# Compressed-attention branch regrouped by KV group: PSUM bank assignment of the scores and the index order of everything downstream

A Trainium2 kernel in raw Bass, reviewed for correctness before it was run.

## The reference

~~~python
import math
import jax, jax.numpy as jnp
from jax import lax
import numpy as np
D_MODEL = 1024
BATCH = 1
SEQ = 512
DEPTH = 1
HEAD_DIM = 64
N_HEADS = D_MODEL // HEAD_DIM
H_A = N_HEADS // 2
H_B = N_HEADS - H_A
G_B = 2
R_B = H_B // G_B
BLK_A = 256
TOPK_A = 3
QC_A = 32
CMP_LEN = 32
CMP_STRIDE = 16
CMP_HIDDEN = 256
SEL_BLK = 64
SEL_TOPK = 16
WINDOW = 512
QC_B = 64
N_BUCKETS = 32
MAX_DIST = 128
FFN_HIDDEN = ((8 * D_MODEL // 3 + 255) // 256) * 256
ADA_CHUNKS = 6
PAD_MULT = 256
W_IN_COLS = 3 * H_A * HEAD_DIM + H_B * HEAD_DIM + 6 * G_B * HEAD_DIM + 3 * H_B
NEG = -1e30
BIG = 1e9
EPS = 1e-6
kernel_name = 'hymba_moba_nsa_t5bias_adaln_swiglu'
def rmsnorm(x, g):
    xf = x.astype(jnp.float32)
    y = xf * lax.rsqrt(jnp.mean(xf * xf, axis=-1, keepdims=True) + EPS)
    return (y * g.astype(jnp.float32)).astype(x.dtype)
def t5_bucket(dist):
    max_exact = N_BUCKETS // 2
    d = jnp.maximum(dist, 0)
    df = jnp.maximum(d, 1).astype(jnp.float32)
    large = max_exact + (jnp.log(df / max_exact) / math.log(MAX_DIST / max_exact)
                         * (N_BUCKETS - max_exact)).astype(jnp.int32)
    large = jnp.minimum(large, N_BUCKETS - 1)
    return jnp.where(d < max_exact, d, large)
def masked_softmax(logits, mask):
    z = jnp.where(mask, logits.astype(jnp.float32), NEG)
    p = jax.nn.softmax(z, axis=-1)
    return jnp.where(mask, p, 0.0)
def moba_attention(q, k, v, tab):
    B, H, Sp, D = q.shape
    nb = Sp // BLK_A
    n_sel = max(1, min(TOPK_A, nb - 1))
    scale = D ** -0.5
    kb = k.reshape(B, H, nb, BLK_A, D)
    vb = v.reshape(B, H, nb, BLK_A, D)
    kmean = jnp.mean(kb.astype(jnp.float32), axis=3)
    bi = jnp.arange(B)[:, None, None, None]
    hi = jnp.arange(H)[None, :, None, None]
    blk_ids = jnp.arange(nb)
    offs = jnp.arange(BLK_A)
    n_chunks = Sp // QC_A
    q_chunks = q.reshape(B, H, n_chunks, QC_A, D).transpose(2, 0, 1, 3, 4)
    def chunk(args):
        ci, qc = args
        pos_q = ci * QC_A + jnp.arange(QC_A)
        own = (ci * QC_A) // BLK_A
        s = jnp.einsum('bhqd,bhnd->bhqn', qc.astype(jnp.float32), kmean)
        s = jnp.where(blk_ids < own, s, -jnp.inf)
        top_s, top_i = lax.top_k(s, n_sel)
        sel_ok = jnp.isfinite(top_s)
        kg = kb[bi, hi, top_i]
        vg = vb[bi, hi, top_i]
        key_pos = top_i[..., None] * BLK_A + offs
        l_sel = jnp.einsum('bhqd,bhqnkd->bhqnk', qc, kg).astype(jnp.float32) * scale
        l_sel = l_sel + tab[hi[..., None], t5_bucket(pos_q[:, None, None] - key_pos)]
        l_sel = l_sel.reshape(B, H, QC_A, n_sel * BLK_A)
        m_sel = jnp.broadcast_to(sel_ok[..., None], (B, H, QC_A, n_sel, BLK_A)).reshape(B, H, QC_A, n_sel * BLK_A)
        k_own = lax.dynamic_slice_in_dim(k, own * BLK_A, BLK_A, axis=2)
        v_own = lax.dynamic_slice_in_dim(v, own * BLK_A, BLK_A, axis=2)
        own_pos = own * BLK_A + offs
        l_own = jnp.einsum('bhqd,bhkd->bhqk', qc, k_own).astype(jnp.float32) * scale
        l_own = l_own + tab[:, t5_bucket(pos_q[:, None] - own_pos[None, :])]
        m_own = jnp.broadcast_to(own_pos[None, :] <= pos_q[:, None], l_own.shape)
        p = masked_softmax(jnp.concatenate([l_sel, l_own], axis=-1),
                           jnp.concatenate([m_sel, m_own], axis=-1)).astype(v.dtype)
        p_sel, p_own = p[..., :n_sel * BLK_A], p[..., n_sel * BLK_A:]
        return (jnp.einsum('bhqk,bhqkd->bhqd', p_sel, vg.reshape(B, H, QC_A, n_sel * BLK_A, D))
                + jnp.einsum('bhqk,bhkd->bhqd', p_own, v_own))
    out = lax.map(chunk, (jnp.arange(n_chunks), q_chunks))
    return out.transpose(1, 0, 3, 2, 4).reshape(B, Sp, H * D)
def compress(kv, pe, w1, w2):
    B, G, Sp, D = kv.shape
    n_cmp = (Sp - CMP_LEN) // CMP_STRIDE + 1
    idx = jnp.arange(n_cmp)[:, None] * CMP_STRIDE + jnp.arange(CMP_LEN)[None, :]
    blocks = kv[:, :, idx] + pe
    hid = jax.nn.gelu(blocks.reshape(B, G, n_cmp, CMP_LEN * D) @ w1)
    return hid @ w2
def nsa_attention(q, k_cmp, v_cmp, k_sel, v_sel, k_win, v_win, gates, tab):
    B, G, R, Sp, D = q.shape
    scale = D ** -0.5
    n_cmp = k_cmp.shape[2]
    nb = Sp // SEL_BLK
    n_sel = min(SEL_TOPK, nb)
    cmp_end = jnp.arange(n_cmp) * CMP_STRIDE + CMP_LEN - 1
    cs = jnp.arange(n_cmp)[:, None] * CMP_STRIDE
    ss = jnp.arange(nb)[None, :] * SEL_BLK
    overlap = ((cs < ss + SEL_BLK) & (cs + CMP_LEN > ss)).astype(jnp.float32)
    ksb = k_sel.reshape(B, G, nb, SEL_BLK, D)
    vsb = v_sel.reshape(B, G, nb, SEL_BLK, D)
    k_win_p = jnp.pad(k_win, ((0, 0), (0, 0), (WINDOW, 0), (0, 0)))
    v_win_p = jnp.pad(v_win, ((0, 0), (0, 0), (WINDOW, 0), (0, 0)))
    bi = jnp.arange(B)[:, None, None, None]
    gi = jnp.arange(G)[None, :, None, None]
    hb = jnp.arange(H_B).reshape(1, G, R, 1, 1)
    blk_ids = jnp.arange(nb)
    offs = jnp.arange(SEL_BLK)
    win_offs = jnp.arange(WINDOW + QC_B)
    n_chunks = Sp // QC_B
    q_chunks = q.reshape(B, G, R, n_chunks, QC_B, D).transpose(3, 0, 1, 2, 4, 5)
    g_chunks = gates.reshape(B, G, R, n_chunks, QC_B, 3).transpose(3, 0, 1, 2, 4, 5)
    def chunk(args):
        ci, qc, gc = args
        pos_q = ci * QC_B + jnp.arange(QC_B)
        l_c = jnp.einsum('bgrqd,bgnd->bgrqn', qc, k_cmp).astype(jnp.float32) * scale
        p_c = masked_softmax(l_c, cmp_end[None, :] <= pos_q[:, None])
        o_c = jnp.einsum('bgrqn,bgnd->bgrqd', p_c.astype(v_cmp.dtype), v_cmp)
        imp = jnp.einsum('bgrqn,nj->bgqj', p_c, overlap)
        cur = pos_q // SEL_BLK
        ok = blk_ids[None, :] <= cur[:, None]
        forced = (blk_ids[None, :] == 0) | (blk_ids[None, :] == cur[:, None]) | (blk_ids[None, :] == cur[:, None] - 1)
        score = jnp.where(ok, jnp.where(forced, BIG, imp), -jnp.inf)
        top_s, top_i = lax.top_k(score, n_sel)
        sel_ok = jnp.isfinite(top_s)
        kg = ksb[bi, gi, top_i]
        vg = vsb[bi, gi, top_i]
        n_keys = n_sel * SEL_BLK
        key_pos = (top_i[..., None] * SEL_BLK + offs).reshape(B, G, QC_B, n_keys)
        l_s = jnp.einsum('bgrqd,bgqnkd->bgrqnk', qc, kg).reshape(B, G, R, QC_B, n_keys).astype(jnp.float32) * scale
        l_s = l_s + tab[hb, t5_bucket(pos_q[:, None] - key_pos)[:, :, None]]
        m_s = ((key_pos <= pos_q[:, None]) & jnp.repeat(sel_ok, SEL_BLK, axis=-1))[:, :, None]
        p_s = masked_softmax(l_s, m_s).astype(v_sel.dtype)
        o_s = jnp.einsum('bgrqk,bgqkd->bgrqd', p_s, vg.reshape(B, G, QC_B, n_keys, D))
        kw = lax.dynamic_slice_in_dim(k_win_p, ci * QC_B, WINDOW + QC_B, axis=2)
        vw = lax.dynamic_slice_in_dim(v_win_p, ci * QC_B, WINDOW + QC_B, axis=2)
        w_pos = ci * QC_B - WINDOW + win_offs
        dist = pos_q[:, None] - w_pos[None, :]
        m_w = (dist >= 0) & (dist < WINDOW) & (w_pos[None, :] >= 0)
        l_w = jnp.einsum('bgrqd,bgkd->bgrqk', qc, kw).astype(jnp.float32) * scale
        l_w = l_w + tab[:, t5_bucket(dist)].reshape(G, R, QC_B, WINDOW + QC_B)
        p_w = masked_softmax(l_w, m_w).astype(v_win.dtype)
        o_w = jnp.einsum('bgrqk,bgkd->bgrqd', p_w, vw)
        return gc[..., 0:1] * o_c + gc[..., 1:2] * o_s + gc[..., 2:3] * o_w
    out = lax.map(chunk, (jnp.arange(n_chunks), q_chunks, g_chunks))
    return out.transpose(1, 0, 4, 2, 3, 5).reshape(B, Sp, G * R * D)
def setup_inputs(seed: int = 0) -> dict:
    key = jax.random.key(seed)
    ks = jax.random.split(key, 24)
    L, D, DH = DEPTH, D_MODEL, HEAD_DIM
    def nrm(k, shape, s):
        return jax.random.normal(k, shape, jnp.float32) * s
    def gain(k, shape):
        return 1.0 + 0.05 * jax.random.normal(k, shape, jnp.float32)
    return {
        'x': nrm(ks[0], (BATCH, SEQ, D), 1.0),
        'c': nrm(ks[1], (BATCH, D), 1.0),
        'rel_bias': nrm(ks[2], (N_BUCKETS, N_HEADS), 0.5),
        'w_ada': nrm(ks[3], (L, D, ADA_CHUNKS * D), 0.5 * D ** -0.5),
        'b_ada': nrm(ks[4], (L, ADA_CHUNKS * D), 0.01),
        'g_mix': gain(ks[5], (L, D)),
        'w_in': nrm(ks[6], (L, D, W_IN_COLS), D ** -0.5),
        'q_norm_a': gain(ks[7], (L, DH)),
        'k_norm_a': gain(ks[8], (L, DH)),
        'q_norm_b': gain(ks[9], (L, DH)),
        'k_norm_cmp': gain(ks[10], (L, DH)),
        'k_norm_sel': gain(ks[11], (L, DH)),
        'k_norm_win': gain(ks[12], (L, DH)),
        'cmp_pe_k': nrm(ks[13], (L, CMP_LEN, DH), 0.5),
        'cmp_w1_k': nrm(ks[14], (L, CMP_LEN * DH, CMP_HIDDEN), (CMP_LEN * DH) ** -0.5),
        'cmp_w2_k': nrm(ks[15], (L, CMP_HIDDEN, DH), CMP_HIDDEN ** -0.5),
        'cmp_pe_v': nrm(ks[16], (L, CMP_LEN, DH), 0.5),
        'cmp_w1_v': nrm(ks[17], (L, CMP_LEN * DH, CMP_HIDDEN), (CMP_LEN * DH) ** -0.5),
        'cmp_w2_v': nrm(ks[18], (L, CMP_HIDDEN, DH), CMP_HIDDEN ** -0.5),
        'w_out': nrm(ks[19], (L, D, D), D ** -0.5),
        'g_ffn': gain(ks[20], (L, D)),
        'w_gu': nrm(ks[21], (L, D, 2 * FFN_HIDDEN), D ** -0.5),
        'w_down': nrm(ks[22], (L, FFN_HIDDEN, D), FFN_HIDDEN ** -0.5),
    }
def reference(x, c, rel_bias, w_ada, b_ada, g_mix, w_in, q_norm_a, k_norm_a, q_norm_b,
              k_norm_cmp, k_norm_sel, k_norm_win, cmp_pe_k, cmp_w1_k, cmp_w2_k,
              cmp_pe_v, cmp_w1_v, cmp_w2_v, w_out, g_ffn, w_gu, w_down):
    B, S, D = x.shape
    DH = HEAD_DIM
    Sp = -(-S // PAD_MULT) * PAD_MULT
    tab = rel_bias.T
    tab_a, tab_b = tab[:H_A], tab[H_A:]
    sizes = [H_A * DH] * 3 + [H_B * DH] + [G_B * DH] * 6 + [3 * H_B]
    split_at = [int(v) for v in np.cumsum(sizes)[:-1]]
    def heads_a(t):
        return t.reshape(B, Sp, H_A, DH).transpose(0, 2, 1, 3)
    def kv_heads(t):
        return t.reshape(B, Sp, G_B, DH).transpose(0, 2, 1, 3)
    for l in range(DEPTH):
        mod = jax.nn.silu(c) @ w_ada[l] + b_ada[l]
        sh_m, sc_m, gt_m, sh_f, sc_f, gt_f = jnp.split(mod, ADA_CHUNKS, axis=-1)
        h = rmsnorm(x, g_mix[l]) * (1.0 + sc_m[:, None]) + sh_m[:, None]
        h = jnp.pad(h, ((0, 0), (0, Sp - S), (0, 0)))
        proj = h @ w_in[l]
        qa, ka, va, qb, kc, vc, ksl, vsl, kwn, vwn, gl = jnp.split(proj, split_at, axis=-1)
        qa = rmsnorm(heads_a(qa), q_norm_a[l])
        ka = rmsnorm(heads_a(ka), k_norm_a[l])
        o_a = moba_attention(qa, ka, heads_a(va), tab_a)
        qb = rmsnorm(qb.reshape(B, Sp, G_B, R_B, DH).transpose(0, 2, 3, 1, 4), q_norm_b[l])
        k_cmp = rmsnorm(compress(kv_heads(kc), cmp_pe_k[l], cmp_w1_k[l], cmp_w2_k[l]), k_norm_cmp[l])
        v_cmp = compress(kv_heads(vc), cmp_pe_v[l], cmp_w1_v[l], cmp_w2_v[l])
        k_s = rmsnorm(kv_heads(ksl), k_norm_sel[l])
        k_w = rmsnorm(kv_heads(kwn), k_norm_win[l])
        gates = jax.nn.sigmoid(gl.reshape(B, Sp, G_B, R_B, 3).transpose(0, 2, 3, 1, 4))
        o_b = nsa_attention(qb, k_cmp, v_cmp, k_s, kv_heads(vsl), k_w, kv_heads(vwn), gates, tab_b)
        mix = jnp.concatenate([o_a, o_b], axis=-1)[:, :S]
        x = x + gt_m[:, None] * (mix @ w_out[l])
        h = rmsnorm(x, g_ffn[l]) * (1.0 + sc_f[:, None]) + sh_f[:, None]
        gate, up = jnp.split(h @ w_gu[l], 2, axis=-1)
        x = x + gt_f[:, None] * ((jax.nn.silu(gate) * up) @ w_down[l])
    return x
_drawn_inputs = setup_inputs
def setup_inputs(seed=0):
    import zlib
    import numpy as np
    out = dict(_drawn_inputs(seed))
    spreads = {}
    factors = {'rel_bias': 3.057,
     'b_ada': 5.937,
     'g_mix': 8.0,
     'q_norm_a': 8.0,
     'k_norm_a': 8.0,
     'q_norm_b': 8.0,
     'k_norm_cmp': 8.0,
     'k_norm_sel': 8.0,
     'k_norm_win': 8.0,
     'cmp_pe_k': 8.0,
     'cmp_w1_k': 3.113,
     'cmp_w2_k': 2.994,
     'g_ffn': 3.941}
    for name, (base, spread) in spreads.items():
        noise = np.random.default_rng([zlib.crc32(name.encode()), seed]).standard_normal(out[name].shape)
        drawn = base * np.exp(spread * noise) if base else spread * noise
        out[name] = __import__('jax').numpy.asarray(drawn.astype(out[name].dtype))
    for name, factor in factors.items():
        out[name] = (out[name] * factor).astype(out[name].dtype)
    return out
~~~

## The kernel before

This version failed with a data race:

~~~text
PsumBankConflict: PSUM bank conflict (core 0): PE WRITE(ps7) and the earlier PE WRITE(ps7) both use PSUM bank 7, partitions 0-31, and nothing orders them: the earlier instruction is PE instruction #699 and engine PE is only synchronized with PE instructions through #663. PSUM collision: two Tensor Engine matmuls from different row tiles (stationary operands at SBUF partitions 0 and 64, tiling mode 64x128) write the same PSUM bank quadrant (partitions 0-127 and 0-127) without ordering. The PE array runs different row tiles of one tiling mode concurrently; on trn2 this is NRT error 1004 (PSUM_COLLISION) at 4 or more fp32 columns per matmul and silently wrong sums at 1-2 columns. Order the two with a semaphore wait, or put them on different banks. (neuron-cc's scheduler fences such pairs, in a pass concourse does not run; Tile serializes the accesses to each PSUM bank.)
Prior Instruction I-2995 :  PE Matmult out=[dt.float32@ps7_set+96:[[512, 128], [1, 32]]] in=[dt.float32@kcT_set:[[32, 64], [1, 32]], dt.float32@QT_set+3456:[[4096, 64], [1, 128]]] start_tensor_calc=True stop_tensor_calc=True tile_size=(64, 128) tile_position=(0, 0) 
Current Instruction I-2996 :  PE Matmult out=[dt.float32@ps7_set+128:[[512, 128], [1, 32]]] in=[dt.float32@kcT_set+2048:[[32, 64], [1, 32]], dt.float32@QT_set+265216:[[4096, 64], [1, 128]]] start_tensor_calc=True stop_tensor_calc=True tile_size=(64, 128) tile_position=(64, 0) 
~~~

Parts that the change does not touch are left out, as marked.

~~~python
import math
from contextlib import ExitStack
import numpy as np
import concourse.bass as bass
from concourse import mybir
F32 = mybir.dt.float32
F32R = mybir.dt.float32r
ALU = mybir.AluOpType
ACT = mybir.ActivationFunctionType
AXX = mybir.AxisListType.X
P = 128
SEQ, D = 512, 1024
T = SEQ // P
KD = D // P
DH = 64
FFN = 2816
NF = FFN // P
NB_, MAX_DIST = 32, 128
EPS = 1e-6
NEG = -1e30
SCALE = DH ** -0.5
CL, CS = 32, 16
NCMP = (SEQ - CL) // CS + 1
NC = 32
U = 1024
W_T, W_QB, W_KV, W_QA, W_KA, W_VA = 0, 2, 6, 10, 14, 18
W_OUT, W_GU, W_DN = 22, 30, 30 + 2 * NF
N_W = W_DN + NF
N_EARLY = 16
C_C, C_BM, C_GM, C_GF, C_BF, C_GAIN, C_PE = 0, 8, 24, 32, 40, 64, 70
N_COLS = C_PE + 2 * CL // 2
G_QB, G_KSL, G_KWN, G_QA, G_KA, G_KCMP = range(6)
S_ID, S_ONE, S_MASK, S_VALID = 0, 128, 256, 384
BV = 640
def view(ap, dims, off=0):
    return bass.AP(ap.tensor, ap.offset + off, [list(ap.ap[0])] + dims)
def layer(nc, wst, ada_e, ada_l, xd, cols, shc, oneh, rel, brow, wgl, w1, w2, out):
    bvd = nc.dram_tensor("bias_by_distance", (16, BV), F32, kind="Internal").ap()
    x_v = xd.rearrange("b (t p) d -> p (b t) d", p=P)
    out_v = out.rearrange("b (t p) d -> p (b t) d", p=P)
    with ExitStack() as top:
        def sb(name, shape, dt=F32, ctx=top):
            return ctx.enter_context(nc.sbuf_tensor(name, shape, dt))
        def sem(name):
            return top.enter_context(nc.semaphore(name))
        ps = [top.enter_context(nc.psum_tensor(f"ps{i}", [P, 512], F32)) for i in range(8)]
# ... lines 47 to 61 left out
        G = sb("G", [P, 24, T])
# ... lines 63 to 68 left out
        QT = sb("QT", [P, 8, SEQ], F32, ca)
        KT = sb("KT", [P, 6, SEQ], F32, ca)
        VA = sb("VA", [P, T, 512], F32, ca)
        VB = sb("VB", [P, T, 256], F32, ca)
# ... lines 73 to 81 left out
        L = sb("L", [P, 4, SEQ], F32, ca)
        PTs = sb("PTs", [P, 4, SEQ], F32, ca)
        with ExitStack() as c:
            ring2 = sb("ring2", [P, 4, U], F32, c)
            sq = sb("sq", [P, 2, 512], F32, c)
            R = sb("R", [P, 2, CL // 2, 2, NC], F32, c)
# ... lines 88 to 101 left out
            gv = sb("gv", [P, 8, T], F32, c)
            cst = sb("cst", [P, 4, 32], F32, c)
            rel_s = sb("rel_s", [33, 16], F32, c)
            with ExitStack() as c2:
# ... lines 106 to 112 left out
            with ExitStack() as c2:
                cm = sb("cm", [P, 32, NC], F32, c2)
                PcT = sb("PcT", [P, 8, P], F32, c2)
        with ExitStack() as c:
            qs = sb("qs", [P, SEQ], F32, c)
            ks = sb("ks", [P, SEQ], F32, c)
            bias = sb("bias", [P, 2, SEQ], F32, c)
            tmpo = sb("tmpo", [P, 2, T, DH], F32, c)
            nmx = sb("nmx", [P, 8], F32, c)
            sums = sb("sums", [P, 8], F32, c)
# ... lines 123 to 154 left out
        s_glh, s_gll, s_glp, s_sig, s_gq = map(sem, "gl_hi gl_lo gl_psum gates_done gq_done".split())
        s_csc, s_cm, s_cex, s_cpt, s_cpte, s_pvc, s_mixc = map(
            sem, "cs_psum cm_done c_exp pcT_psum pcT_evac pvc_psum mixc_done".split())
        s_tp, s_tpev, s_vz = map(sem, "tp_psum tp_evac vbd_zero".split())
# ... lines 159 to 169 left out
        TP = ([("q", 4 + i) for i in range(4)] + [("gtm", 0), ("kb", 4), ("kb", 5), ("gtm", 1), ("col", 2)]
              + [("col", 3), ("col", 4)] + [("q", i) for i in range(4)] + [("vcmp", 0)]
              + [("col", 5), ("col", 6), ("col", 7)] + [("k", i) for i in range(4)])
        N_A = 4
        SLOT = [(w % 4) for w in range(N_W)]
# ... lines 175 to 177 left out
        def _(sp):
# ... lines 179 to 214 left out
            def stage(u, a, qi, ki):
                if u is not None:
                    sp.wait_ge(s_L, 8 * u + 4 * a)
                h = slice(64 * a, 64 * a + 64)
                sp.dma_start(qs[h, :], QT[h, bass.ds(qi, 1), :].rearrange("p o n -> p (o n)")).then_inc(s_stg[a], 16)
                sp.dma_start(ks[h, :], KT[h, bass.ds(ki, 1), :].rearrange("p o n -> p (o n)")).then_inc(s_stg[a], 16)
                sp.dma_start(bias[:, a, :], bass.AP(bvd.tensor, qi * (2 * BV) + a * BV, [[1, P], [1, SEQ]])
                             ).then_inc(s_stg[a], 16)
            sp.wait_ge(s_tpev, len(TP))
            sp.wait_ge(s_mixc, 4)
            sp.wait_ge(s_bvd, 16)
            for a in range(2):
# ... lines 227 to 253 left out
        def _(pool):
# ... lines 255 to 266 left out
            for kv in range(2):
                for g in range(2):
                    win = view(Kst[:, kv, g, :], [[1, CL // 2], [CS // 2, NCMP]])
                    pe_ = view(par[:, C_PE + 16 * kv:C_PE + 16 * kv + 16], [[1, CL // 2], [0, NCMP]])
                    nc.gpsimd.tensor_tensor(R[:, kv, :, g, 0:NCMP], win, pe_, ALU.add).then_inc(s_R, 1)
            for w in range(W_KV, W_OUT + 4):
# ... lines 273 to 290 left out
        def _(act):
# ... lines 292 to 347 left out
            def normed_block(blk, b, width, v_dst):
                if b >= 2:
                    act.wait_ge(s_tp, {2: 4, 3: 7}[b])
                for t in range(T):
# ... lines 352 to 355 left out
                    square(4 * b + t, ps[t][:, 0:width], width).then_inc(s_ev, 1)
                h = width // DH
                act.wait_ge(s_ssr, 4 * b + 4)
                nc.scalar.activation(stb[:, b, 0:T * h], ssb[:, b, 0:T * h], ACT.Sqrt, bias=eps[:, :],
                                     scale=1.0 / DH).then_inc(s_std, 1)
            def evac_tp(n):
                kind, j = TP[n]
                bank = ps[4 + n % 2]
                act.wait_ge(s_tp, n + 1)
                if kind == "q":
                    g = gq[:, 0:1] if j >= 4 else gq[:, 1:2]
                    i = nc.scalar.activation(QT[:, j, :], bank[:, :], ACT.Copy, scale=g)
                elif kind in ("k", "kb"):
                    gi = C_GAIN + (G_KA if kind == "k" else G_KSL + j - 4)
# ... lines 370 to 374 left out
                else:
                    act.wait_ge(s_vz, 1)
                    for t in range(T):
                        r = slice(32 * t, 32 * t + 32)
                        i = nc.scalar.activation(Vbd[r, :, t, :], bank[r, 0:128].rearrange("p (g d) -> p g d", g=2),
                                                 ACT.Copy)
# ... lines 381 to 395 left out
            act.wait_ge(s_kcp, 1)
            kc_ps = ps[7][0:NC, 0:128].rearrange("p (g d) -> p g d", g=2)
            nc.scalar.activation(kcn[:, :, :], kc_ps, ACT.Copy)
            nc.scalar.activation(kcq[:, :, :], kc_ps, ACT.Square).then_inc(s_kce, 1)
            act.wait_ge(s_kcr, 1)
            nc.scalar.activation(kcs[:, 1, :], kcs[:, 0, :], ACT.Sqrt, bias=eps[0:NC, :], scale=1.0 / DH
                                 ).then_inc(s_kcst, 1)
            act.wait_ge(s_glp, 1)
# ... lines 404 to 411 left out
            act.wait_ge(s_kctp, 1)
            nc.scalar.activation(kcT[:, :], ps[7][:, 256:288], ACT.Copy,
                                 scale=par[:, C_GAIN + G_KCMP:C_GAIN + G_KCMP + 1]).then_inc(s_kcT, 1)
            act.wait_ge(s_hid, 2)
            nc.scalar.activation(hidv[:, :, :, :, :].rearrange("p h g t n -> p (h g) t n"),
                                 view(ps[6][:, 0:128], [[NC, 4], [0, T], [1, NC]]),
                                 ACT.Gelu_apprx_tanh).then_inc(s_gelu, 1)
            for w in (18, 19, 20):
# ... lines 420 to 499 left out
        def _(dve):
            chain = [0]
            def link(ins):
                chain[0] += 1
                ins.then_inc(s_dch, 1)
                dve.wait_ge(s_dch, chain[0])
            dve.wait_ge(s_par, 16)
            nc.vector.tensor_scalar(gq[:, 0:1], par[:, C_GAIN + G_QB:C_GAIN + G_QB + 1], SCALE, None, ALU.mult)
            nc.vector.tensor_scalar(gq[:, 1:2], par[:, C_GAIN + G_QA:C_GAIN + G_QA + 1], SCALE, None, ALU.mult
                                    ).then_inc(s_gq, 1)
            dve.wait_ge(s_xst, 1)
            link(nc.vector.reciprocal(xrs[:, :], xst[:, :]))
            for t in range(T):
                nc.vector.tensor_scalar(xn[:, t, :], x0[:, t, :], xrs[:, t:t + 1], None, ALU.mult).then_inc(s_xn, 1)
            def split(kk, hbuf, hi_t, lo_t, hfs, his, los):
                dve.wait_ge(hfs, kk + 1)
# ... lines 516 to 519 left out
            for kk in range(KD):
                dve.wait_ge(s_adamm, 2 * kk + 2)
                link(nc.vector.tensor_tensor(modm[:, kk, :], ps[6 + kk % 2][:, 0:2],
                                             par[:, C_BM + 2 * kk:C_BM + 2 * kk + 2], ALU.add))
                nc.vector.scalar_tensor_tensor(am[:, kk:kk + 1], modm[:, kk, 0:1], 1.0,
                                               par[:, C_GM + kk:C_GM + kk + 1], ALU.add, ALU.mult).then_inc(s_mod, 1)
                split(kk, hf, h1hi, h1lo, s_hf, s_hhi, s_hlo)
            dve.wait_ge(s_glh, 1)
# ... lines 528 to 530 left out
            def late(k):
# ... lines 532 to 534 left out
                for c in range(2):
                    w_ = ring2[:, k % 4, 512 * c:512 * c + 512]
                    s_ = silc[:, 2 * cp + c:2 * cp + c + 1]
                    if cp == 0 and c == 0:
                        i = nc.vector.tensor_scalar(a_, w_, s_, None, ALU.mult)
                    else:
                        dve.wait_ge(s_ach, achain[0])
                        i = nc.vector.scalar_tensor_tensor(a_, w_, s_, a_, ALU.mult, ALU.add)
                    achain[0] += 1
                    i.then_inc(s_ach, 1)
            def norm_block(b, h):
                for t in range(T):
                    q = 4 * b + t
                    dve.wait_ge(s_ev, {0: 0, 1: 4, 2: 8, 3: 12}[b] + t + 1)
                    nc.vector.tensor_reduce(ssb[:, b, t * h:t * h + h],
                                            sq[:, q % 2, 0:64 * h].rearrange("p (h d) -> p h d", d=DH), AXX, ALU.add
                                            ).then_inc(s_ssr, 1)
                dve.wait_ge(s_std, b + 1)
                link(nc.vector.reciprocal(rsb[:, b, 0:T * h], stb[:, b, 0:T * h]))
                v = nat[:, b % 2, :, 0:64 * h].rearrange("p t (h d) -> p t h d", d=DH)
                nc.vector.tensor_tensor(v, v, view(rsb[:, b, 0:1], [[h, T], [1, h], [0, DH]]), ALU.mult
                                        ).then_inc(s_nrm, 1)
            def lates(a, b):
                for k in range(a, b):
                    late(k)
            lates(0, 6)
            norm_block(0, 8)
            lates(6, 14)
            norm_block(1, 4)
            dve.wait_ge(s_kce, 1)
            nc.vector.tensor_reduce(kcs[:, 0, :], kcq[:, :, :], AXX, ALU.add).then_inc(s_kcr, 1)
            dve.wait_ge(s_kcst, 1)
            link(nc.vector.reciprocal(kcs[:, 2, :], kcs[:, 1, :]))
            nc.vector.tensor_tensor(kcn[:, :, :], kcn[:, :, :], view(kcs[:, 2, 0:1], [[1, 2], [0, DH]]), ALU.mult
                                    ).then_inc(s_kcn, 1)
            dve.wait_ge(s_sig, 1)
            dve.wait_ge(s_shp, 16)
            link(nc.vector.tensor_tensor(gv[:, :, :], G[:, 0:8, :],
                                         view(shp[:, S_VALID:S_VALID + 1], [[0, 8], [1, T]]), ALU.mult))
            lates(14, 22)
            norm_block(2, 8)
            lates(22, 30)
            dve.wait_ge(s_csc, 2)
            mask = view(shp[:, S_MASK:S_MASK + 1], [[0, 4], [1, P]])
            for b in range(2):
                i = nc.vector.tensor_tensor(cm[:, 16 * b:16 * b + 16, :].rearrange("p (r t) n -> p r (t n)", t=T),
                                            ps[6 + b][:, :].rearrange("p (r m) -> p r m", r=4), mask, ALU.add)
            link(i)
            link(nc.vector.tensor_reduce(cst[:, 0, :], cm[:, :, :], AXX, ALU.max))
            nc.vector.tensor_tensor(cm[:, :, :], cm[:, :, :], view(cst[:, 0, 0:1], [[1, 32], [0, NC]]),
                                    ALU.subtract).then_inc(s_cm, 1)
            dve.wait_ge(s_cex, 1)
            link(nc.vector.tensor_reduce(cst[:, 1, :], cm[:, :, :], AXX, ALU.add))
            link(nc.vector.reciprocal(cst[:, 2, :], cst[:, 1, :]))
            link(nc.vector.tensor_tensor(cst[:, 3, :], cst[:, 2, :], gv[:, :, :].rearrange("p c t -> p (c t)"),
                                         ALU.mult))
            norm_block(3, 8)
            lates(30, 32)
            dve.wait_ge(s_cpt, 2)
            for b in range(2):
                nc.vector.tensor_copy(PcT[:, 4 * b:4 * b + 4, :].rearrange("p r q -> p (r q)"), ps[6 + b][:, :]
                                      ).then_inc(s_cpte, 1)
            for p in range(4):
                dve.wait_ge(s_pvc, p + 1)
                nc.vector.tensor_tensor(
                    mix[:, :, 512 + 128 * p:640 + 128 * p].rearrange("p t (a d) -> p a t d", a=2),
                    ps[p][:, :].rearrange("p (a t d) -> p a t d", a=2, t=T),
                    view(cst[:, 3, 8 * p:8 * p + 1], [[4, 2], [1, T], [0, DH]]), ALU.mult).then_inc(s_mixc, 1)
            def logits(N, n, u_stage):
                t, a = n % 4, n % 8 // 4
                w = P * (t + 1)
                dve.wait_ge(s_S, N + 1)
                dve.wait_ge(s_T, N + 1)
                if t == 0:
                    dve.wait_ge(s_stg[a], 48 * u_stage + 48)
                dve.sem_inc(s_begun)
                b_ = bias[:, a, 0:w][:, ::-1]
                nc.vector.tensor_tensor_reduce(out=L[:, t, 0:w], in0=ps[t][:, 0:w], in1=b_, scale=-1.0, scalar=3e38,
                                               op0=ALU.add, op1=ALU.min, accum_out=nmx[:, n % 8:n % 8 + 1]
                                               ).then_inc(s_L, 1)
            def copy_p(N, n):
                dve.wait_ge(s_T, N + 5)
                dve.wait_ge(s_PV, N + 1)
                w = P * (n % 4 + 1)
                nc.vector.tensor_copy(PTs[:, n % 4, 0:w], ps[4 + n % 2][:, 0:w]).then_inc(s_Cd, 1)
            def norm_half(u, a, qi, br, i_n):
                dve.wait_ge(s_PV, 8 * u + (4 * a + 8))
                nc.vector.reciprocal(rec[:, a, :], sums[:, 4 * a:4 * a + 4]).then_inc(s_nch, 1)
                dve.wait_ge(s_nch, i_n + 1)
                o_ = ps[6 + a][:, 0:T * DH].rearrange("p (t d) -> p t d", t=T)
                if br is None:
                    m = mix[:, :, bass.ds(128 * qi + 64 * a, 64)]
                    nc.vector.tensor_tensor(m, o_, view(rec[:, a, 0:1], [[1, T], [0, DH]]), ALU.mult
                                            ).then_inc(s_N, 1)
                    return
                g = G[:, bass.ds(2 * qi + (8 * br + a - 8), 1), :].rearrange("p o t -> p (o t)")
                nc.vector.tensor_tensor(recg[:, a, :], rec[:, a, :], g, ALU.mult).then_inc(s_nch, 1)
                dve.wait_ge(s_nch, i_n + 2)
                dve.wait_ge(s_add, 2 * (u - N_A) + (a + 1))
                nc.vector.tensor_tensor(tmpo[:, a, :, :], o_, view(recg[:, a, 0:1], [[1, T], [0, DH]]), ALU.mult
                                        ).then_inc(s_N, 1)
            def slot(u, n, qi, br, n0, last=False):
                if not (last and n >= 5):
                    logits(8 * u + (n + 3), n + 3, u + (n + 3) // 8)
                if (n + 1) % 4 >= 2:
                    copy_p(8 * u + (n + 1), n + 1)
                if n in (3, 7):
                    a = n // 4
                    norm_half(u, a, qi, br, n0 + a * (1 if br is None else 2))
            dve.wait_ge(s_mixc, 4)
            nc.vector.memset(nmx[:, :], 0.0).then_inc(s_L, 4)
            nc.vector.memset(rec[:, :, :], 0.0).then_inc(s_N, 2)
            nc.vector.memset(recg[:, :, :], 0.0).then_inc(s_add, 2)
# ... lines 648 to 666 left out
            dve.wait_ge(s_tpev, len(TP))
            link(nc.vector.tensor_tensor(modfb[:, :], modf[:, :], par[:, C_BF:C_BF + 24], ALU.add))
            nc.vector.scalar_tensor_tensor(af[:, :], modfb[:, 8:16], 1.0, par[:, C_GF:C_GF + KD], ALU.add, ALU.mult
                                           ).then_inc(s_modf, 1)
            dve.wait_ge(s_x1in, 16)
            for h in range(2):
                for t in range(T):
                    q = T * h + t
                    c_ = slice(512 * h, 512 * h + 512)
                    if t < T - 1:
                        dve.wait_ge(s_op, 3 * h + t + 1)
                    else:
                        dve.wait_ge(s_mm, W_OUT + 4 * h + 4)
                    if q >= 2:
                        dve.wait_ge(s_x1, q - 1)
                    nc.vector.tensor_tensor(ob[:, q % 2, :], ps[4 + t][:, :], gtm[:, c_], ALU.mult
                                            ).then_inc(s_ot, 1)
                    dve.wait_ge(s_ot, q + 1)
                    nc.vector.tensor_tensor(x1[:, t, c_], x1[:, t, c_], ob[:, q % 2, :], ALU.add).then_inc(s_x1, 1)
            dve.wait_ge(s_x2st, 1)
            link(nc.vector.reciprocal(xrs[:, :], xst[:, :]))
            for t in range(T):
                nc.vector.tensor_scalar(xn2[:, t, :], x1[:, t, :], xrs[:, t:t + 1], None, ALU.mult).then_inc(s_xn2, 1)
            for kk in range(KD):
                split(kk, hf2, mhi, mlo, s_hf2, s_h2hi, s_h2lo)
            nc.vector.memset(sil[:, 0, 0:1], 0.0).then_inc(s_prod, 2)
            nc.vector.memset(actf[:, 0, 0:1], 0.0).then_inc(s_alo, 2)
            with dve.Fori(0, NF // 2) as i:
                for jj in range(2):
                    dve.wait_ge(s_sil, 2 * i + (jj + 1))
                    dve.wait_ge(s_alo, 2 * i + (jj + 1))
                    nc.vector.tensor_tensor(actf[:, jj, :], ps[2 * jj + 1][:, :], sil[:, jj, :], ALU.mult
                                            ).then_inc(s_prod, 1)
                    dve.wait_ge(s_prod, 2 * i + (jj + 3))
# ... lines 701 to 705 left out
            for dt in range(KD):
                if dt % 2 == 0:
                    dve.wait_ge(s_dn, dt + 1)
                    nc.vector.tensor_scalar(yT[:, dt, :], ps[dt][:, :], modfb[:, 16 + dt:17 + dt], None, ALU.mult
                                            ).then_inc(s_nrm, 1)
            for t in range(T):
                for h in range(2):
                    dve.wait_ge(s_ytp, 2 * t + h + 1)
                    nc.vector.tensor_tensor(yo[:, t, 512 * h:512 * h + 512], ps[2 * t + h][:, :],
                                            x1[:, t, 512 * h:512 * h + 512], ALU.add).then_inc(s_yo, 1)
        @block.tensor
        def _(pe):
            PASSES = ((0, 0), (0, 1), (1, 0))
            W2 = (whi, wlo)
            pe.wait_ge(s_rel, 48)
            nc.tensor.matmul(ps[6][0:16, 0:512], rel_s[:, :], oneh_s[:, 0:512], start=True, stop=True)
            nc.tensor.matmul(ps[7][0:16, 0:BV - 512], rel_s[:, :], oneh_s[:, 512:BV], start=True, stop=True
                             ).then_inc(s_bvp, 1)
            pe.wait_ge(s_silc, 1)
            pe.wait_ge(s_shp, 16)
            pe.wait_ge(s_bvs, 2)
            for kk in range(KD):
                if kk >= 2:
                    pe.wait_ge(s_mod, kk - 1)
                for e in (2 * kk, 2 * kk + 1):
                    pe.wait_ge(s_raw[e % 4], 16 * (e // 4 + 1))
                    for c in range(KD):
                        mm = nc.tensor.matmul(ps[6 + kk % 2][:, e % 2:e % 2 + 1], raw[:, e % 4, P * c:P * c + P], silc[:, c:c + 1],
                                              start=(c == 0), stop=(c == KD - 1))
                    mm.then_inc(s_adamm, 1)
# ... lines 736 to 739 left out
                for t in range(T):
                    mm = nc.tensor.transpose(ps[4 + kk % 2][:, P * t:P * t + P], xn[:, t, P * kk:P * kk + P], ident)
                mm.then_inc(s_htp, 1)
            pe.wait_ge(s_hlo, KD)
            H1 = (h1hi, h1lo)
            for w in range(W_T, W_QB):
                pe.wait_ge(s_lo, w + 1)
                for kv in range(2):
                    for k4 in range(4):
                        kk = 4 * w + k4
                        for i, (s, m) in enumerate(PASSES):
                            mm = nc.tensor.matmul(ps[4 + kv][:, :],
                                                  W2[s][:, SLOT[w], 256 * k4 + P * kv:256 * k4 + P * kv + P],
                                                  H1[m][:, kk, :], start=(kk == 0 and i == 0),
                                                  stop=(kk == KD - 1 and i == 2))
                mm.then_inc(s_mm, 1)
            def natural(w0, blk, acts, banks, out_sem, ev=None):
                for r in range(4):
                    pe.wait_ge(s_lo, w0 + r + 1)
                    for t in range(T):
                        if r == 0 and ev is not None:
                            ev(t)
                        for k2 in range(2):
                            kk = 2 * r + k2
                            for i, (s, m) in enumerate(PASSES):
                                mm = nc.tensor.matmul(banks[t][:, :], acts[s][:, kk, P * t:P * t + P],
                                                      W2[m][:, SLOT[w0 + r], 512 * k2:512 * k2 + 512],
                                                      start=(kk == 0 and i == 0), stop=(kk == KD - 1 and i == 2))
# ... lines 768 to 775 left out
            def tp(n):
# ... lines 777 to 782 left out
                if kind in ("q", "k", "kb"):
                    half = 0 if kind == "q" else 1
                    pe.wait_ge(s_nrm, {("q", True): 1, ("kb", True): 2, ("q", False): 3, ("k", False): 4}[kind, j >= 4])
                    c = P * (j % 4)
                    for t in range(T):
                        mm = nc.tensor.transpose(bank[:, P * t:P * t + P], nat[:, half, t, c:c + P], ident)
                elif kind == "gtm":
                    pe.wait_ge(s_ach, 8 * (j + 1))
                    pe.wait_ge(s_brow, 16)
                    nc.tensor.matmul(bank[:, :], ones, acc[j], start=True, stop=False)
                    mm = nc.tensor.matmul(bank[:, :], ones[0:1, :], brow_s[0:1, 512 * j:512 * j + 512],
                                          start=False, stop=True)
                elif kind == "col":
                    pe.wait_ge(s_ach, 8 * (j + 1))
                    for q in range(4):
                        mm = nc.tensor.matmul(bank[:, q:q + 1], acc[j][:, P * q:P * q + P], ones[:, 0:1],
                                              start=True, stop=True)
                else:
                    pe.wait_ge(s_gelu, 2)
                    for g in range(2):
                        for ht in range(2):
                            mm = nc.tensor.matmul(bank[:, DH * g:DH * g + DH],
                                                  hidv[:, ht, g, :, :].rearrange("p t n -> p (t n)"),
                                                  w2s[:, 1, ht, :], start=(ht == 0), stop=(ht == 1))
                mm.then_inc(s_tp, 1)
            def hidden(kv):
                pe.wait_ge(s_w1, 16 * (kv + 1))
                pe.wait_ge(s_R, 4)
                if kv == 1:
                    pe.wait_ge(s_sig, 1)
                for ht in range(2):
                    for c in range(CL // 2):
                        mm = nc.tensor.matmul(ps[6][:, 64 * ht:64 * ht + 64], w1s[:, c, P * ht:P * ht + P],
                                              R[:, kv, c, :, :].rearrange("p g n -> p (g n)"),
                                              start=(c == 0), stop=(c == CL // 2 - 1))
                mm.then_inc(s_hid, 1)
            natural(W_QB, 0, H1, ps, s_pj, evacuated(0))
            hidden(0)
            natural(W_KV, 1, H1, ps, s_pj, evacuated(1))
            for n in range(5):
                tp(n)
            pe.wait_ge(s_gelu, 1)
            pe.wait_ge(s_w2, 16)
            for g in range(2):
                for ht in range(2):
                    mm = nc.tensor.matmul(ps[7][0:NC, DH * g:DH * g + DH], hidk[:, ht, NC * g:NC * g + NC],
                                          w2s[:, 0, ht, :], start=(ht == 0), stop=(ht == 1))
            mm.then_inc(s_kcp, 1)
            pe.wait_ge(s_gll, 1)
            for t in range(T):
                for kk in range(KD):
                    for i, (s, m) in enumerate(PASSES):
                        mm = nc.tensor.matmul(ps[6][:, 24 * t:24 * t + 24], H1[s][:, kk, P * t:P * t + P],
                                              (glh, gll)[m][:, kk, :], start=(kk == 0 and i == 0),
                                              stop=(kk == KD - 1 and i == 2))
            mm.then_inc(s_glp, 1)
            natural(W_QA, 2, H1, ps, s_pj, evacuated(2))
            for n in range(5, 9):
                tp(n)
            pe.wait_ge(s_kcn, 1)
            nc.tensor.transpose(ps[7][:, 256:288], kcn[:, :, :].rearrange("p g d -> p (g d)"), ident[0:NC, 0:NC]
                                ).then_inc(s_kctp, 1)
            hidden(1)
            pe.wait_ge(s_kcT, 1)
            pe.wait_ge(s_tpev, 4)
            pe.wait_ge(s_sig, 1)
            for b in (1, 0):
                if b == 0:
                    pe.wait_ge(s_gelu, 2)
                for p in (2 * b, 2 * b + 1):
                    for a in range(2):
                        for t in range(T):
                            h = slice(64 * a, 64 * a + 64)
                            c = NC * (8 * (p % 2) + 4 * a + t)
                            mm = nc.tensor.matmul(ps[6 + b][:, c:c + NC], QT[h, 4 + p, P * t:P * t + P], kcT[h, :],
                                                  start=True, stop=True)
                mm.then_inc(s_csc, 1)
            natural(W_KA, 3, H1, ps, s_pj, evacuated(3))
            for n in range(9, 16):
                tp(n)
            pe.wait_ge(s_cex, 1)
            for b in range(2):
                for q in range(4):
                    r = 4 * b + q
                    mm = nc.tensor.transpose(ps[6 + b][:, P * q:P * q + P],
                                             cm[:, 4 * r:4 * r + 4, :].rearrange("p t n -> p (t n)"), ident)
                mm.then_inc(s_cpt, 1)
            natural(W_VA, 4, H1, ps, s_pj, evacuated(4))
            for n in range(16, len(TP)):
                tp(n)
            pe.wait_ge(s_cpte, 2)
            pe.wait_ge(s_ev, 20)
            for p in range(4):
                for a in range(2):
                    mm = nc.tensor.matmul(ps[p][:, 256 * a:256 * a + 256], PcT[:, 2 * p + a, :],
                                          Vbd[:, a, :, :].rearrange("p t d -> p (t d)"), start=True, stop=True)
                mm.then_inc(s_pvc, 1)
            def scores(N, n, u_stage):
                t, a = n % 4, n % 8 // 4
                if t == 0:
                    pe.wait_ge(s_stg[a], 48 * u_stage + 48)
                pe.wait_ge(s_L, N + 1)
                h = slice(64 * a, 64 * a + 64)
                w = P * (t + 1)
                nc.tensor.matmul(ps[t][:, 0:w], qs[h, P * t:P * t + P], ks[h, 0:w], start=True, stop=True
                                 ).then_inc(s_S, 1)
            def transposes(N, n, u, idx):
                t = n % 4
                pe.wait_ge(s_E, N + 1)
                pe.wait_ge(s_Cd if t < 2 else s_Ca, idx)
                for j in range(t + 1):
                    mm = nc.tensor.transpose(ps[4 + t % 2][:, P * j:P * j + P], L[:, t, P * j:P * j + P], ident)
                mm.then_inc(s_T, 1)
            def products(N, n, u, V, vcol, idx):
                t, a = n % 4, n % 8 // 4
                pe.wait_ge(s_Ca if t < 2 else s_Cd, idx)
                if t == 0:
                    pe.wait_ge(s_N, 2 * u + (a + 1))
                for j in range(t + 1):
                    mm = nc.tensor.matmul(ps[6 + a][:, DH * t:DH * t + DH], PTs[:, t, P * j:P * j + P],
                                          V[:, j, bass.ds(vcol + 64 * a, 64)], start=(j == 0), stop=(j == t))
                mm.then_inc(s_PV, 1)
            def t_idx(u, n):
                t, a = n % 4, n // 4
                return 4 * u + (2 * a + (t + 1 if t < 2 else t - 1)) + (0 if t < 2 else 2)
            def p_idx(u, n):
                t, a = n % 4, n // 4
                return 4 * u + (2 * a + t % 2 + 3)
            def slot(u, n, V, vcol, last=False):
                m = n + 3
                if not (last and m >= 8):
                    scores(8 * u + m, m, u + m // 8)
                m = n + 1
                if not (last and m >= 8):
                    transposes(8 * u + m, m, u, t_idx(u + 1, 0) if m == 8 else t_idx(u, m))
                products(8 * u + n, n, u, V, vcol, p_idx(u, n))
            pe.wait_ge(s_L, 4)
            pe.wait_ge(s_tpev, len(TP))
            tiny = [nc.tensor.matmul(ps[4][:, 0:1], ident, ones[:, 0:1], start=True, stop=True) for _ in range(4)]
            tiny[0].then_inc(s_T, 4)
            tiny[1].then_inc(s_PV, 4)
# ... lines 924 to 940 left out
            for kk in range(KD):
                if kk >= 2:
                    pe.wait_ge(s_mlo, kk - 1)
                for t in range(T):
                    mm = nc.tensor.transpose(ps[kk % 2][:, P * t:P * t + P], mix[:, t, P * kk:P * kk + P], ident)
                mm.then_inc(s_mtp, 1)
            M1 = (mhi, mlo)
# ... lines 948 to 954 left out
            for kk in range(KD):
                if kk >= 2:
                    pe.wait_ge(s_hf2, kk - 1)
                for t in range(T):
                    mm = nc.tensor.transpose(ps[4 + kk % 2][:, P * t:P * t + P], xn2[:, t, P * kk:P * kk + P], ident)
                mm.then_inc(s_h2tp, 1)
            pe.wait_ge(s_h2lo, KD)
            with pe.Fori(0, NF // 2) as i:
                for jj in range(2):
                    for r in range(2):
# ... lines 965 to 968 left out
                        for gu in range(2):
                            for k4 in range(4):
                                kk = 4 * r + k4
                                for q, (s, m) in enumerate(PASSES):
                                    c = 256 * k4 + P * gu
                                    mm = nc.tensor.matmul(ps[2 * jj + gu][:, :], W2[s][:, SLOT[w0], c:c + P],
                                                          M1[m][:, kk, :], start=(kk == 0 and q == 0),
                                                          stop=(kk == KD - 1 and q == 2))
                        mm.then_inc(s_mm, 1)
            def down(w, slot, k, first, last):
                pe.wait_ge(s_lo, w + 1)
                for dt in range(KD):
                    for q, (s, m) in enumerate(PASSES):
                        rhs = (ahi, alo)[m][:, bass.ds(k, 1), :].rearrange("p o n -> p (o n)")
                        mm = nc.tensor.matmul(ps[dt][:, :], W2[s][:, slot, P * dt:P * dt + P], rhs,
                                              start=(first and q == 0), stop=(last and q == 2))
                    if last:
# ... lines 986 to 998 left out
            for t in range(T):
                for h in range(2):
                    for q in range(4):
                        dt = 4 * h + q
                        mm = nc.tensor.transpose(ps[2 * t + h][:, P * q:P * q + P], yT[:, dt, P * t:P * t + P], ident)
                    mm.then_inc(s_ytp, 1)
def shape_constants():
# ... lines 1006 to 1008 left out
    q = np.arange(P)[:, None, None] + P * np.arange(T)[None, :, None]
    n = np.arange(NC)[None, None, :]
    hidden = (n * CS + CL - 1 > q) | (n >= NCMP)
    shc[:, S_MASK:S_MASK + P] = np.where(hidden, NEG, 0.0).reshape(P, P)
# ... lines 1013 to 1021 left out
def kernel(**inputs):
# ... lines 1023 to 1028 left out
    qa, ka, va, qb, kc, vc, ksl, vsl, kwn, vwn, gl = (w_in[:, :, o[i]:o[i + 1]] for i in range(11))
    pairs = lambda w: w.reshape(P, KD, 2, 4, DH).transpose(0, 1, 3, 2, 4).reshape(P, KD, 512)
    wst = np.empty((N_W, P, U), np.float32)
    def put(w0, blk, per):
# ... lines 1033 to 1040 left out
    wo = a["w_out"][0]
    wo = np.concatenate([wo[:512], wo[512:].reshape(2, 4, DH, D).transpose(1, 0, 2, 3).reshape(512, D)])
    wo = rows(wo, D)
    put(W_OUT, wo[:, :, :512], 2)
# ... lines 1045 to 1065 left out
    for i, name in enumerate(("cmp_pe_k", "cmp_pe_v")):
        cols[:, C_PE + 16 * i:C_PE + 16 * i + 16] = a[name][0].reshape(CL // 2, 2 * DH).T
    r = a["rel_bias"]
    rel = np.concatenate([r[:, :8], r[:, 8:].reshape(NB_, 2, 4).transpose(0, 2, 1).reshape(NB_, 8)], 1)
    wgl = gl.reshape(P, KD, 2, 4, 3).transpose(0, 1, 4, 3, 2).reshape(P, KD, 24)
    w1 = np.stack([a[n][0].reshape(CL // 2, P, 256).transpose(1, 0, 2) for n in ("cmp_w1_k", "cmp_w1_v")])
    w2 = np.stack([a[n][0].reshape(2, P, DH).transpose(1, 0, 2) for n in ("cmp_w2_k", "cmp_w2_v")], 1)
    shc, oneh = shape_constants()
    nc = _bacc.Bacc("TRN2", target_bir_lowering=False, num_devices=1)
    arrays, args = {}, []
    for name, v in (("wst", wst), ("ada_e", ada_e), ("ada_l", ada_l), ("x", a["x"]), ("cols", cols), ("shc", shc),
                    ("oneh", oneh), ("rel", rel), ("brow", b[2:3]), ("wgl", wgl), ("w1", w1), ("w2", w2)):
        arrays[name + "_dram"] = v = np.ascontiguousarray(v)
        args.append(nc.dram_tensor(name + "_dram", v.shape, mybir.dt.from_np(v.dtype), kind="ExternalInput").ap())
    out = nc.dram_tensor("out_dram", (1, SEQ, D), F32, kind="ExternalOutput").ap()
# ... lines 1081 to 1084 left out
~~~

## The change

The compressed-block scores contract over 64 rows, so the two KV groups sit in different row tiles of the PE array, and the old layout put both groups into each score bank. The new layout gives each group `a` its own bank, `ps[6 + a]`, so that a bank receives score matmuls from only one row tile. The row index of the scores, softmax statistics and transposed probabilities becomes (group, pair, block) instead of (pair, group, block). The gate product, the probability-times-value matmuls and the write into `mix` are re-indexed to match.

~~~diff
--- before.py
+++ after.py
@@ -585,10 +585,11 @@
                                     ALU.subtract).then_inc(s_cm, 1)
             dve.wait_ge(s_cex, 1)
             link(nc.vector.tensor_reduce(cst[:, 1, :], cm[:, :, :], AXX, ALU.add))
             link(nc.vector.reciprocal(cst[:, 2, :], cst[:, 1, :]))
-            link(nc.vector.tensor_tensor(cst[:, 3, :], cst[:, 2, :], gv[:, :, :].rearrange("p c t -> p (c t)"),
-                                         ALU.mult))
+            link(nc.vector.tensor_tensor(cst[:, 3, :].rearrange("p (a q t) -> p a q t", a=2, t=T),
+                                         cst[:, 2, :].rearrange("p (a q t) -> p a q t", a=2, t=T),
+                                         view(gv[:, 0:1, 0:1], [[T, 2], [2 * T, 4], [1, T]]), ALU.mult))
             norm_block(3, 8)
             lates(30, 32)
             dve.wait_ge(s_cpt, 2)
             for b in range(2):
@@ -598,9 +599,9 @@
                 dve.wait_ge(s_pvc, p + 1)
                 nc.vector.tensor_tensor(
                     mix[:, :, 512 + 128 * p:640 + 128 * p].rearrange("p t (a d) -> p a t d", a=2),
                     ps[p][:, :].rearrange("p (a t d) -> p a t d", a=2, t=T),
-                    view(cst[:, 3, 8 * p:8 * p + 1], [[4, 2], [1, T], [0, DH]]), ALU.mult).then_inc(s_mixc, 1)
+                    view(cst[:, 3, 4 * p:4 * p + 1], [[16, 2], [1, T], [0, DH]]), ALU.mult).then_inc(s_mixc, 1)
             def logits(N, n, u_stage):
                 t, a = n % 4, n % 8 // 4
                 w = P * (t + 1)
                 dve.wait_ge(s_S, N + 1)
@@ -845,18 +846,17 @@
             hidden(1)
             pe.wait_ge(s_kcT, 1)
             pe.wait_ge(s_tpev, 4)
             pe.wait_ge(s_sig, 1)
-            for b in (1, 0):
-                if b == 0:
+            for a in (1, 0):
+                if a == 0:
                     pe.wait_ge(s_gelu, 2)
-                for p in (2 * b, 2 * b + 1):
-                    for a in range(2):
-                        for t in range(T):
-                            h = slice(64 * a, 64 * a + 64)
-                            c = NC * (8 * (p % 2) + 4 * a + t)
-                            mm = nc.tensor.matmul(ps[6 + b][:, c:c + NC], QT[h, 4 + p, P * t:P * t + P], kcT[h, :],
-                                                  start=True, stop=True)
+                for p in range(4):
+                    for t in range(T):
+                        h = slice(64 * a, 64 * a + 64)
+                        c = NC * (4 * p + t)
+                        mm = nc.tensor.matmul(ps[6 + a][:, c:c + NC], QT[h, 4 + p, P * t:P * t + P], kcT[h, :],
+                                              start=True, stop=True)
                 mm.then_inc(s_csc, 1)
             natural(W_KA, 3, H1, ps, s_pj, evacuated(3))
             for n in range(9, 16):
                 tp(n)
@@ -873,9 +873,9 @@
             pe.wait_ge(s_cpte, 2)
             pe.wait_ge(s_ev, 20)
             for p in range(4):
                 for a in range(2):
-                    mm = nc.tensor.matmul(ps[p][:, 256 * a:256 * a + 256], PcT[:, 2 * p + a, :],
+                    mm = nc.tensor.matmul(ps[p][:, 256 * a:256 * a + 256], PcT[:, 4 * a + p, :],
                                           Vbd[:, a, :, :].rearrange("p t d -> p (t d)"), start=True, stop=True)
                 mm.then_inc(s_pvc, 1)
             def scores(N, n, u_stage):
                 t, a = n % 4, n % 8 // 4
~~~

## The check

The check is the build for the chip, then a run in the instruction-level simulator with its race detector on. The run must end, and the outputs must be finite and agree with the reference within bounds. The ways it can end:

A. it passes
B. a data race: two accesses to the same memory (SBUF, PSUM or DRAM) that nothing orders, a PSUM bank conflict among them
C. a semaphore race: a wait that different increments can meet, or an increment or clear that is not ordered with a wait and can change what the wait sees
D. deadlock or hang: instructions wait on each other for ever, whether the build finds the cycle, the simulator stops, or the run times out
E. NaN or inf turns up in an output or on the way
F. wrong values: finite, but they differ from the reference by more than the check allows
G. a read of memory that was never written or still holds another tile's data, or an access out of bounds
H. the build refuses the kernel: no space, an operand or instruction that the hardware rules do not allow, or a check of the builder such as low-precision accumulation
I. the chip stops the program with an error

## The review, before the run

**Row tiles per bank (the old failure).** The score loop is now `for a in (1, 0)`, writing `ps[6 + a][:, c:c + NC]` with operands `QT[h, ...]` and `kcT[h, :]`, `h = slice(64 * a, 64 * a + 64)`. Bank 7 sees only row tile 64 and bank 6 only row tile 0. The two tiles may still run concurrently, but on different banks, which the Trainium skill's PSUM page describes as clean.

**Earlier users of these banks.**
- Bank 7 last held the `kcn` transpose. `pe.wait_ge(s_kcT, 1)` follows ACT's read of it.
- Bank 6 last held `hidden(1)`. `if a == 0: pe.wait_ge(s_gelu, 2)` follows ACT's Gelu read. The loop order (1, 0) keeps bank 7 first, and this guard, tied to `a == 0`, still precedes bank 6.

**Later users.** There are two `s_csc` increments, one per bank, and DVE waits `s_csc, 2` before reading either. The transposes back into banks 6 and 7 wait on `s_cex`, which follows DVE's reads through `s_cm`. These counts are unchanged.

**Other 64-row matmuls.** Only `scores` in the attention loop uses both row tiles. It reuses `ps[t]` every four steps with `a` alternating. `pe.wait_ge(s_L, N + 1)`, with `s_L` starting at 4, requires `logits(N-4)`, which itself waited for that earlier score. This reuse is ordered.

**Index trace.**
- Score column: `c = NC * (4 * p + t)`, at most 32·15+32 = 512, so the bank is exactly filled. The row in `cm` is 16a + 4p + t.
- Mask: the bank is read as (r=4, m=128) with r = p and m = 32t + n. That matches `S_MASK`, which is flat (t, n) and broadcast over r.
- Gates: `wgl` is transposed to (branch, pair, group), so `gv` holds group a of pair p at flat 4(2p+a)+t. The view `[[T, 2], [2 * T, 4], [1, T]]` gives 4a + 8q + t, which is equal. The `cst` views split 32 as a=2, q=4, t=4. All three operands are [128, 2, 4, 4], within three free dimensions.
- Transposes: r = 4b + q takes rows 16b + 4q onward, so `PcT[:, r, :]` now means r = 4a + p. The product reads `PcT[:, 4 * a + p, :]` against `Vbd[:, a, ...]`, which is consistent.
- Output: `ps[p]` is (a t d). The scale view starts at 4p with steps `[[16, 2], [1, T], [0, DH]]`, giving 16a + 4p + t. Destination columns 512 + 128p + 64a + d match the `w_out` reorder (pair, group).

**Initialisation and numerics.** The score loop covers all 16 (p, t) pairs per bank, so all 512 columns read by DVE are written. Every score is a single start/stop matmul, so no accumulation group spans another. Fully masked rows give a uniform softmax and are zeroed through `S_VALID` in `gv`. Column n = 31 depends on padding of `R` in code not shown and not changed.

**DVE chaining.** `gv` was produced under `link`, and `cst[:, 2]` is linked before the new product. The product is itself linked before `mix` reads it.

**Attention loop counts.** With `s_T` and `s_PV` starting at 4 and `s_N` at 2, the waits N+1, N+5 and 2u+a+1 match the tile reuse. `t_idx` and `p_idx` fit an initial 2 on `s_Ca` and `s_Cd`, set in lines not shown.

**Least trusted place.** The previous run stopped at PE instruction 700, so that run says nothing about the compressed softmax, the attention loops, the output projection or the FFN. Several ACT, Pool and SP sections of those are not visible. A second race or an accuracy miss there would be independent of this edit. The q and k gains are scaled by eight, so the softmaxes are sharp, but the score matmuls use fp32 operands and the visible projections run three hi/lo passes.

Chances: A 0.67, B 0.11, C 0.03, D 0.05, E 0.02, F 0.07, G 0.02, H 0.02, I 0.01.

Forecast: A.

## The result

The version passed the check.

## Why

**What the failing run pins.** The tool named two fp32 score matmuls in bank 7, at `ps7_set+96` with `tile_position=(0, 0)` and at `ps7_set+128` with `tile_position=(64, 0)`. In the old loop the first trip is `b = 1`. There `c = NC * (8 * (p % 2) + 4 * a + t)` gives 96 at p=2, a=0, t=3 and 128 at p=2, a=1, t=0. The QT offsets agree: 3456 = 6·512 + 384, and 265216 = 64·4096 + 3072. So the conflict was the first switch of group inside one bank, and each bank held three such switches.

**Why the conflict is gone.** The bank is now chosen by `a` in `ps[6 + a][:, c:c + NC]`, and the row tile by `h = slice(64 * a, 64 * a + 64)`. Within this loop the row tile changes once, and the bank changes with it. No wait was added between the matmuls. The passing run, with the race detector on, shows that the detector accepts separate banks without one.

**Entry to the banks.**
- Bank 7 previously held the `kcn` transpose. ACT reads it and then increments `s_kcT`, which PE awaits with `pe.wait_ge(s_kcT, 1)`.
- Bank 6 previously held `hidden(1)`. ACT's Gelu reads it, and the bank-6 trip waits under `if a == 0: pe.wait_ge(s_gelu, 2)`.
- Had that wait been tied to the second trip while the order became (0, 1), bank 6 would have been written with nothing ordering it after the Gelu read (not run).

**Exit from the banks.** Each trip increments `s_csc` once, and DVE waits with `dve.wait_ge(s_csc, 2)`. The transposes that refill the banks wait on `s_cex`; by the semaphore names it follows an exp that waits on `s_cm`, and so DVE's reads, though ACT's lines for it are not printed. The change leaves these counts alone.

**Row order.** A score row is now 16a + 4p + t, and every consumer has to agree.
- Each bank is still copied into 16 rows of `cm`. The mask repeats over four groups of (t, n), so it does not depend on which heads they are.
- Gates sit at 8p + 4a + t in `gv`, and `[[T, 2], [2 * T, 4], [1, T]]` reads 4a + 8q + t.
- Transpose r covers rows 4r to 4r + 3, so r = 4a + p, as in `PcT[:, 4 * a + p, :]`.
- The final scale starts at 4p with steps `[[16, 2], [1, T], [0, DH]]`, again 16a + 4p + t.

Keeping `2 * p + a` would have fed p=2, a=0 from slot 4, which is pair 0 of group 1, against group 0's values. Keeping the flat `gv` would have applied gates of other heads. Either slip gives finite wrong values with no race to report (not run).

**Coverage.** The 16 (p, t) pairs give 16 distinct blocks of 32 columns, the last ending at 32·15 + 32 = 512, so all columns DVE reads are written. Each score is one matmul with `start=True, stop=True`, so no sum stays open across another matmul's clear of the accumulate bits.

**The other printed place with row tiles 0 and 64.** `scores` alternates row tiles on `ps[t]` every four steps. `pe.wait_ge(s_L, N + 1)`, with `s_L` seeded at 4, needs `logits` of step N − 4, which had itself waited for that earlier score.

**Not settled.** The failing run stopped at this loop, so only the final pass vouches for what PE does after it. How near the outputs came to the bounds is not shown.

## On a chip

The pass leaves open whether two row tiles writing separate banks at the same time behave on silicon as in the simulator; the tool message offers separate banks as a remedy, and the Trainium skill's "TensorE: Matmul & The Clock Gate" page describes row-tile packing with outputs in different banks. It also leaves open the accuracy of the Sqrt, Exp and Gelu tables on the chip, since nothing shown says how closely the simulator follows them.

## The review in hindsight

The forecast was right. The deciding step was pairing bank with row tile: "Bank 7 sees only row tile 64 and bank 6 only row tile 0." The index trace then followed 16a + 4p + t through gates, transposes, products and output, which is where a regrouping like this would have failed without a race.

Two statements went beyond their support. The review says concurrent row tiles on different banks are something the PSUM page "describes as clean". That page's clean measurement is for pairs of different engines; for row tiles it states that different ones cannot access one bank at the same time, and reports the error or wrong sums measured when two write one bank and quadrant. The better support was the tool message itself, "or put them on different banks". The review also says the run stopped at "PE instruction 700", while of the two matmuls the message gives a PE number only to the earlier, #699. Neither changes the result.

## What to carry to other kernels

When matmuls contract over fewer than 128 rows, list the row tile (the operands' start partition) beside the PSUM bank of each output. Unless a wait or an explicit drain orders the switch, a bank quadrant should receive only one row tile of a tiling mode; program order on PE is not enough, as the failing run showed. If the remedy regroups the banks, write the new flat row index as a formula and check it against every later view, slice and matmul operand, because a missed one can give finite wrong values and no race report. Check too that a guard before a reused bank moves with that bank and not with the trip number.
